# A change to a kernel

A Trainium2 kernel in Tile. Each change is traced through the code before it is run; then its result is given, and at the end why.

## The inputs

From the reference program:

~~~python
D_MODEL = 1024
BATCH = 1
SEQ = 512
DEPTH = 2
HEAD_DIM = 64
NSA_HEADS = 8
NSA_KV_GROUPS = 2
NSA_HPG = NSA_HEADS // NSA_KV_GROUPS
CMP_LEN = 32
CMP_STRIDE = 16
CMP_HIDDEN = 256
SEL_BLOCK = 64
SEL_TOPK = 16
WINDOW = 512
NSA_QBLOCK = 64
FORCE_BONUS = 1e4
GLA_HEADS = 4
GLA_DK = 32
GLA_DV = 64
GLA_RANK = 16
GLA_TAU = 16.0
GLA_CHUNK = 64
SG_GROUPS = 4
SG_CH = 64
SG_CHUNK = 128
NSA_W = NSA_HEADS * HEAD_DIM
GLA_W = GLA_HEADS * GLA_DV
SG_W = SG_GROUPS * SG_CH
D_MIX = NSA_W + GLA_W + SG_W
KV_W = NSA_KV_GROUPS * HEAD_DIM
IN_SIZES = (NSA_W, KV_W, KV_W, KV_W, KV_W, KV_W, KV_W, NSA_HEADS * 3,
            GLA_HEADS * GLA_DK, GLA_HEADS * GLA_DK, GLA_W, GLA_RANK, GLA_W, 2 * SG_W)
D_IN = sum(IN_SIZES)
D_FF = -(-8 * D_MODEL // (3 * 256)) * 256
ROPE_THETA = 10000.0
NORM_EPS = 1e-6
kernel_name = "hybrid_nsa_gla_gmlp_trunk"
_drawn_inputs = setup_inputs
def setup_inputs(seed: int = 0) -> dict:
    key = jax.random.key(seed)
    ks = jax.random.split(key, 32)
    L = DEPTH
    res = (2.0 * DEPTH) ** -0.5
    def nrm(k, shape, scale):
        return jax.random.normal(k, shape, jnp.float32) * scale
    def gain(k, shape):
        return 1.0 + nrm(k, shape, 0.02)
    return {
        "x": nrm(ks[0], (BATCH, SEQ, D_MODEL), 1.0),
        "attn_norm": gain(ks[1], (L, D_MODEL)),
        "w_in": nrm(ks[2], (L, D_MODEL, D_IN), D_MODEL ** -0.5),
        "cmp_pos_k": nrm(ks[3], (L, CMP_LEN, HEAD_DIM), 0.1),
        "cmp_w1_k": nrm(ks[4], (L, CMP_LEN * HEAD_DIM, CMP_HIDDEN), (CMP_LEN * HEAD_DIM) ** -0.5),
        "cmp_w2_k": nrm(ks[5], (L, CMP_HIDDEN, HEAD_DIM), CMP_HIDDEN ** -0.5),
        "cmp_pos_v": nrm(ks[6], (L, CMP_LEN, HEAD_DIM), 0.1),
        "cmp_w1_v": nrm(ks[7], (L, CMP_LEN * HEAD_DIM, CMP_HIDDEN), (CMP_LEN * HEAD_DIM) ** -0.5),
        "cmp_w2_v": nrm(ks[8], (L, CMP_HIDDEN, HEAD_DIM), CMP_HIDDEN ** -0.5),
        "gla_w_up": nrm(ks[9], (L, GLA_RANK, GLA_HEADS * GLA_DK), GLA_RANK ** -0.5),
        "gla_b_up": nrm(ks[10], (L, GLA_HEADS * GLA_DK), 0.1),
        "gla_norm": gain(ks[11], (L, GLA_DV)),
        "sg_ln_g": gain(ks[12], (L, SG_W)),
        "sg_ln_b": nrm(ks[13], (L, SG_W), 0.02),
        "sg_w": nrm(ks[14], (L, SG_GROUPS, SG_CHUNK, SG_CHUNK), SG_CHUNK ** -0.5),
        "sg_b": 1.0 + nrm(ks[15], (L, SG_GROUPS, SG_CHUNK), 0.1),
        "w_out": nrm(ks[16], (L, D_MIX, D_MODEL), D_MIX ** -0.5 * res),
        "ffn_norm": gain(ks[17], (L, D_MODEL)),
        "w_gate": nrm(ks[18], (L, D_MODEL, D_FF), D_MODEL ** -0.5),
        "w_up": nrm(ks[19], (L, D_MODEL, D_FF), D_MODEL ** -0.5),
        "w_down": nrm(ks[20], (L, D_FF, D_MODEL), D_FF ** -0.5 * res),
        "final_norm": gain(ks[21], (D_MODEL,)),
    }
def setup_inputs(seed=0):
    import zlib
    import numpy as np
    out = dict(_drawn_inputs(seed))
    spreads = {}
    factors = {'attn_norm': 4.717,
     'cmp_pos_k': 8.0,
     'cmp_pos_v': 12.782,
     'gla_b_up': 5.962,
     'gla_norm': 8.0,
     'sg_ln_g': 8.0,
     'sg_ln_b': 8.0,
     'ffn_norm': 4.949,
     'final_norm': 7.546}
    for name, (base, spread) in spreads.items():
        noise = np.random.default_rng([zlib.crc32(name.encode()), seed]).standard_normal(out[name].shape)
        drawn = base * np.exp(spread * noise) if base else spread * noise
        out[name] = __import__('jax').numpy.asarray(drawn.astype(out[name].dtype))
    for name, factor in factors.items():
        out[name] = (out[name] * factor).astype(out[name].dtype)
    return out
~~~

## The kernel

This version passes the check below. Parts that the changes do not touch are left out, as marked.

~~~python
import math
from contextlib import ExitStack
import numpy as np
import concourse.bass as bass
import concourse.tile as tile
from concourse import mybir
from concourse._compat import with_exitstack
F32 = mybir.dt.float32
F32R = mybir.dt.float32r
BF16 = mybir.dt.bfloat16
I32 = mybir.dt.int32
U8 = mybir.dt.uint8
AF = mybir.ActivationFunctionType
ALU = mybir.AluOpType
AX = mybir.AxisListType
P = 128
SEQ = 512
D = 1024
L = 2
KT = D // P
NT = SEQ // P
DFF = 2816
NF = DFF // P
H = 8
G = 2
HD = 64
NC_ = 31
GH = 4
DK = 32
DV = 64
EPS = 1e-6
NEG = -1e30
WPRI = 400
WU = (5, 2, 1)
EPRI = 600
EP = {}
JS = 3
XPOOL = (1,)
WPOOL = {}
WSITE = {}
XKP = ()
SORD = (3, 2, 1, 0)
TT = "tttt"
ATAGS = "gggggggg"
OT = "o"
P0B = (3, 3, 2, 2)
PREP = {(0, 0): (("q", 0), ("q", 1)), (0, 1): (("c", 0),), (0, 3): (("d", 0),), (1, 0): (("q", 2),), (2, 0): (("q", 3),), (2, 3): (("c", 1),),
        (4, 0): (("d", 1),)}
NBOTH = 2
ISP = (3, 1, 0)
ISA = (2,)
PBK = {"g": 2, "s": 3, "t": 2, "o": 1}
JG = ((0,), (1,), (2, 3))
BTAGS = "ggsssgto"
# ... lines 55 to 60 stand in the diff
def shape_constants():
    half = HD // 2
    inv = (1.0 / (np.float32(10000.0) ** (np.arange(half, dtype=np.float32) / np.float32(half)))).astype(np.float32)
    def rope_tab(pos):
        ang = (pos.astype(np.float32)[:, None] * inv[None, :]).astype(np.float32).astype(np.float64)
        c, s = np.cos(ang), np.sin(ang)
        return np.concatenate([c, c, -s, s], axis=1).astype(np.float32)
    tok = rope_tab(np.arange(SEQ)).reshape(NT, P, 2, HD).transpose(1, 2, 0, 3)
    rope = np.ascontiguousarray(tok).reshape(P, 2 * NT * HD)
    cend = np.arange(NC_) * 16 + 31
    ct = rope_tab(np.concatenate([cend, cend]))
    ropec = np.zeros((P, 2 * HD), np.float32)
    ropec[: 2 * NC_] = ct
    j = np.arange(P)
    i = np.arange(P)
    tsel = np.zeros((P, 9, P), np.float32)
    lmask = np.zeros((P, 7, 64), np.float32)
    for l, s in enumerate(LEVELS):
        for t in range(P):
            b = t // (2 * s) * (2 * s)
            m = b + s
            if t >= m:
                tsel[m : t + 1, l, t] = 1
            else:
                tsel[t + 1 : m, l, t] = 1
        up = np.array([b * 2 * s + s + r for b in range(P // (2 * s)) for r in range(s)])
        ub = up // (2 * s)
        lmask[:, l, :] = ((j[:, None] // (2 * s) == ub[None, :]) & (j[:, None] % (2 * s) < s)).astype(np.float32)
    tsel[:, 7, :] = j[:, None] > i[None, :]
    tsel[:, 8, :] = j[:, None] <= i[None, :]
    eye8 = np.eye(P, dtype=np.float32)
    masks8 = np.concatenate([lmask.reshape(P, 448), eye8], axis=1)
    t = np.arange(SEQ).reshape(NT, P)
    cm = np.zeros((P, NT, 32), np.float32)
    for n in range(NT):
        bad = (np.concatenate([cend, [10 ** 6]])[None, :] > t[n][:, None])
        cm[:, n, :] = np.where(bad, NEG, 0.0)
    mb = np.concatenate([np.eye(P), cm.reshape(P, -1)], axis=1).astype(np.float32)
    hones = np.zeros((P, GH), np.float32)
    for h in range(GH):
        hones[h * DK : (h + 1) * DK, h] = 1
    triu = (j[:, None] <= i[None, :]).astype(np.float32)
    fold = np.zeros((2, 64, 2 * NC_), np.float32)
    r31 = np.arange(NC_)
    fold[0, 0, :] = 1
    fold[0, 1 + r31, r31] = 1
    fold[0, 33 + r31, NC_ + r31] = 1
    fold[1, r31, r31] = 1
    fold[1, 32 + r31, NC_ + r31] = 1
    fold[1, 63, :] = 1
    fold = np.repeat(fold, 2, axis=1).transpose(1, 0, 2)
    cf = np.concatenate([rope, ropec, triu, hones,
                         np.ones((P, 1), np.float32), fold.reshape(P, -1)], axis=1).astype(np.float32)
    r64 = np.arange(64)
    am = np.zeros((64, SEQ), np.float32)
    am[:] = np.tile(np.where(i[None, :] < 2 * r64[:, None], MHI, np.where(i[None, :] == 2 * r64[:, None], 1.0, 0.0)), (1, NT))
    bb = np.zeros((64, P), np.float32)
    bb[r64, 2 * r64] = -MBIG / MHI
    bb[r64, 2 * r64 + 1] = -MBIG
    bm = np.zeros((64, 7, P), np.float32)
    for c in MDIAG:
        bm[:, c, :] = bb
    return {"am": am, "bm": bm.reshape(64, 7 * P), "eye": np.eye(P, dtype=np.float32), "cf": cf, "tsel": tsel.reshape(P, -1), "cm": np.concatenate([masks8, mb], axis=1).astype(np.float32)}
class K:
    pass
@with_exitstack
def trunk_kernel(ctx: ExitStack, tc: tile.TileContext, a, out):
    nc = tc.nc
    sq_d = 1.0 / D
    cp = ctx.enter_context(tc.tile_pool(name="cp", bufs=1))
    wp = ctx.enter_context(tc.tile_pool(name="wp", bufs=1))
    kp = ctx.enter_context(tc.tile_pool(name="kp", bufs=1))
    sm = ctx.enter_context(tc.tile_pool(name="sm", bufs=1))
    pp = ctx.enter_context(tc.tile_pool(name="pp", bufs=1, space=bass.MemoryType.PSUM))
    uid = [0]
    def nm(s):
        uid[0] += 1
        return f"{s}_{uid[0]}"
    PB = PBK
    banks = pp.tile([P, 8, 512], F32, name="banks")
# ... lines 141 to 145 left out
    def small(n, tag, bufs=4, dt=F32):
        return sm.tile([P, n], dt, tag=tag, name=nm(tag), bufs=bufs)
    sm.tile([P, 32], F32, name="pad_sm")
    ident = cp.tile([P, P], F32, name="ident")
# ... lines 150 to 173 left out
        cmr = wp.tile([P, 1024], F32, tag="raw", name="cmr", bufs=3)
# ... lines 175 to 188 left out
    q.dma_start(ident, a["eye"])
# ... lines 190 to 195 left out
    gtr = nc.tensor.transpose(gps0[:, 0:16], ga_raw, ident[0:16, 0:16])
# ... lines 197 to 200 left out
    def load_vectors():
# ... lines 202 to 209 left out
        nc.tensor.transpose(vps[:, 0:P], raw0[:, 0:P], ident)
# ... lines 211 to 221 left out
    xT = cp.tile([P, KT, SEQ], F32, name="xT")
# ... lines 223 to 247 left out
    def kt_tile():
        return kp.tile([P, 2, 2, SEQ], F32R, tag="kt", name=nm("kt"), bufs=6)
# ... lines 250 to 262 left out
            raw = wp.tile([P, 1024], F32, tag="raw", name=nm("raw"), bufs=3)
        loads(raw)
        return w_split(n, raw, pri, hl)
    def w_split(n, raw, pri=WPRI, hl=None):
        if hl is None:
            hl = wp.tile([P, 2, 1024], F32R, tag="hl", name=nm("hl"), bufs=4)
# ... lines 269 to 278 left out
        hl = w_unit(nk * w, loads, pri, raw, hl)
# ... lines 280 to 286 left out
    class Norm:
        def __init__(self):
            self.acc = sm.tile([P, SEQ], F32, tag="nacc", name=nm("nacc"), bufs=1)
            self.n = 0
        def add(self, src):
            if self.n == 0:
                nc.scalar.activation(self.acc, src, AF.Square)
            else:
                s = sm.tile([P, SEQ], F32, tag="nsq", name=nm("nsq"), bufs=1)
# ... lines 296 to 307 left out
        def broadcast(self):
            ps = psum("t")
            for t in range(NT):
                nc.tensor.transpose(ps[:, t * P : (t + 1) * P], self.r[:, t : t + 1].to_broadcast([P, P]), ident)
            rb = sm.tile([P, SEQ], F32, tag="rb", name=nm("rb"), bufs=1)
# ... lines 313 to 325 left out
    with tc.tile_pool(name="x0", bufs=1, reuse_waits="tile") as xp:
# ... lines 327 to 339 left out
        first = x_pair(0, 0, 256)
        er = []
        def e_load(q, k0):
            raw = xp.tile([P, D], F32, name=nm("er"))
            er.append((k0, 2, raw))
# ... lines 345 to 348 left out
        held = e_load(nc.sync, 2)
        tc.add_manual_dep(held.ins, first.ins.name, mybir.DependencyInfo(mybir.DependencyClass.Sync, mybir.DependencyReason.DATA),
                          reason="first loads alone")
        with tc.issue_after(held.ins):
# ... lines 353 to 358 left out
        def turn(n, m0, tag):
            ps = psum(tag)
            for m in range(2):
                for t in range(2):
                    nc.tensor.transpose(ps[:, (2 * m + t) * P : (2 * m + t + 1) * P], xs_[n][:, t, (m0 + m) * P : (m0 + m + 1) * P], ident)
            tk = slice(2 * n * P, (2 * n + 2) * P)
            hls = [[xkt[m0 // 2][:, m, s_, tk] for s_ in range(2)] for m in range(2)]
# ... lines 366 to 371 left out
            def keep():
                (nc.vector.tensor_copy if n else nc.scalar.copy)(xT[:, m0 : m0 + 2, tk], ps.rearrange("p (m t) -> p m t", m=2))
            return keep
        def weights(n):
            k0, nk, raw = er[n]
            hl = wp.tile([P, 2, 1024], F32R, tag="hl", name=nm("hl"), bufs=4)
# ... lines 378 to 381 left out
            eu.append((hl.rearrange("p s (k c) -> p s k c", k=2), k0, nk))
            return last
        pw = [psum("g") for _ in range(2)]
        with tc.issue_after(gtr.ins):
            keeps = [turn(0, 0, "s")]
        with tc.issue_after(his[0].ins):
            last = weights(0)
        for n in range(4):
            for p, q in ((0, 0), (1, 0), (0, 1)):
                for kk in range(2):
                    for t in range(2):
                        ins = nc.tensor.matmul(pw[t], xkt[n][:, kk, p, t * P : t * P + P], eu[n][0][:, q, kk, :],
                                               start=n == 0 and p + q + kk == 0, stop=n == 3 and q == 1 and kk == 1)
                with tc.issue_after(ins.ins):
                    if p + q == 0:
                        if n < 3:
                            keeps.append(turn(0, 2 * n + 2, "sst"[n]))
                            last = weights(n + 1)
                        else:
                            with tc.issue_after(los[0].ins):
                                sumsq(0)
                                sumsq(1)
                            keeps.append(turn(1, 0, "s"))
                    elif n == 3:
                        keeps.append(turn(1, 2 if p else 4, "os"[q]))
                        with tc.issue_after(his[0].ins):
# ... lines 408 to 410 left out
        with tc.issue_after(ins.ins):
            keeps.append(turn(1, 6, "s"))
# ... lines 413 to 424 left out
    class Ops:
        def __init__(self, gcols, kts, fp):
# ... lines 427 to 429 left out
            self.t = {5: kt_tile(), 6: kt_tile(), 7: fp.tile([P, 2, 2, SEQ], F32R, name=nm("op7"))}
        def at(self, i, kt, s_):
            if i in self.t:
                c = kt % 2 * 256
                return self.t[i][:, kt // 2, s_, c : c + 256]
            c = 256 if i in (3, 4) else 0
            return self.kts[(2 if i in (2, 4) else 0) + kt // 2][:, kt % 2, s_, c : c + 256]
        def need(self, i):
# ... lines 438 to 441 left out
            for kt in range(4):
# ... lines 443 to 446 left out
                a_, s_ = self.a[:, kt, :], self.s[:, kt, :]
                if i == 5:
                    nc.scalar.activation(a_, x21, AF.Copy, scale=g0)
                    stt(s_, x22, g1, a_, op0=ALU.mult, op1=ALU.subtract)
                    split_psum(hi, lo, s_)
                elif i == 6:
                    stt(s_, x11, g0, s_, op0=ALU.mult, op1=ALU.add)
                    turned(hi, lo, s_)
# ... lines 455 to 457 left out
                elif i == 0:
                    stt(s_, x12, g1, s_, op0=ALU.mult, op1=ALU.subtract)
                else:
                    turned(hi, lo, s_)
    def o_transposed(src, kt):
        for kk in range(2):
            ps = psum("t")
            for t in range(NT):
                nc.tensor.transpose(ps[:, t * P : (t + 1) * P], src[:, t, kk * P : (kk + 1) * P], ident)
            split_psum(kt[:, kk, 0, :], kt[:, kk, 1, :], ps)
    def mixer(l, norm, xkt, eu=None):
# ... lines 469 to 515 left out
        def units(c0, w, nks):
            us, k0 = [], 0
            for nk in nks:
                us.append((w_rows(w_in, k0 * P, nk, c0, w), k0, nk))
                k0 += nk
            return us
        with tc.tile_pool(name=f"mx{l}", bufs=1, reuse_waits="tile") as mp:
            def tmp(n=SEQ, dt=F32):
                return mp.tile([P, SEQ], dt, tag="tmp", name=nm("tmp"), bufs=6)[:, 0:n]
# ... lines 525 to 533 left out
            with tc.tile_pool(name=f"ma{l}", bufs=1, reuse_waits="tile") as ap:
                uv = ap.tile([P, NT, SEQ], F32, name=nm("uv"))
# ... lines 536 to 550 left out
                for g in range(4):
                    nc.tensor.transpose(wps[:, g * P : (g + 1) * P], wraw[:, g * P : (g + 1) * P], ident)
# ... lines 553 to 611 left out
                    raw = wp.tile([P, 1024], F32, tag="raw", name=nm("raw"), bufs=3)
# ... lines 613 to 626 left out
                def compressed(w_i):
# ... lines 628 to 642 left out
                    if w_i == 0:
# ... lines 644 to 655 left out
                        nc.tensor.transpose(kps[:, 0:62], kcd[0:62].rearrange("p a d -> p (a d)"), ident[0:62, 0:62])
# ... lines 657 to 697 left out
                def c1_units():
                    us, k0 = [], 0
                    for nk in (3, 3, 2):
# ... lines 701 to 706 left out
                        us.append((hl[:, :, 0 : nk * 296].rearrange("p s (k c) -> p s k c", k=nk), k0, nk))
# ... lines 708 to 711 left out
                def turn_ga(t):
                    nc.tensor.transpose(gps[0:17, t * P : (t + 1) * P], gas[t], ident)
# ... lines 714 to 734 left out
                ghl = [mp.tile([P, SEQ], F32R, tag="qr", name=nm("ghl"), bufs=4) for _ in range(2)]
                split_psum(ghl[0], ghl[1], gd)
                qkT = [mp.tile([P, SEQ], F32, tag="qr", name=nm("gqk"), bufs=4) for _ in range(2)]
# ... lines 738 to 769 left out
            with tc.tile_pool(name=f"mg{l}", bufs=1, reuse_waits="tile") as gp:
# ... lines 771 to 793 left out
                for n in range(2):
                    ats.append(gp.tile([P, GH, P], F32, name=nm("at")))
# ... lines 796 to 798 left out
                def logits(t, groups):
                    E = Es.get(t)
                    if E is None:
                        E = Es[t] = gp.tile([P, 9, P], F32, tag="E", name=nm("E"), bufs=2)
                    for n in groups:
# ... lines 804 to 807 left out
                        ins = nc.scalar.activation(E[:, c0:c1, :].rearrange("p l i -> p (l i)"), ps, AF.Exp, scale=1.0 / 16)
                    return ins
                def factors(t):
                    E = Es[t]
# ... lines 812 to 824 left out
                def diagonal(t):
                    for h in range(GH):
                        nc.scalar.activation(ats[t % 2][:, h, :], ident, AF.Copy, scale=diag[:, t, h : h + 1])
                def pick(t):
# ... lines 829 to 831 left out
                    for lv in reversed(range(2, 7)):
# ... lines 833 to 837 left out
                        ins = nc.vector.copy_predicated(av, mv, ps.rearrange("p h (b s) -> p h b s", s=s))
                    return ins
# ... lines 840 to 850 left out
                def carry(t):
                    E = Es[t]
                    kps = banks[:, 7, 0:P]
                    nc.tensor.transpose(kps, E[:, 7, :], ident)
# ... lines 855 to 866 left out
                with tc.issue_after(logits(0, (0, 1)).ins):
                    diagonal(0)
                factors(0)
                for t in range(NT):
# ... lines 871 to 886 left out
                    if t < NT - 1:
                        with tc.issue_after(picked.ins):
# ... lines 889 to 903 left out
            with tc.tile_pool(name=f"mt{l}", bufs=1, reuse_waits="tile") as tp_:
                km2 = [tp_.tile([P, 2, SEQ], F32R, name=nm("km2")) for _ in range(G)]
                km1 = [tp_.tile([P, 2, 7, P], F32R, name=nm("km1")) for _ in range(G)]
                qm1 = [tp_.tile([P, SEQ], F32R, name=nm("qm1")) for _ in range(GH)]
# ... lines 908 to 911 left out
                def prep_k(g, b):
                    kd = tmp()
                    c = (b * G + g) * HD
                    nc.vector.tensor_copy(kd.rearrange("p (t r d) -> p t r d", t=NT, r=2),
                                          kr[:, :, c : c + HD].unsqueeze(2).to_broadcast([P, NT, 2, HD]))
                    ps = psum("t")
                    for t in range(NT):
                        nc.tensor.transpose(ps[:, t * P : (t + 1) * P], kd[:, t * P : (t + 1) * P], ident)
                    hi = km2[g][64:128, b, :]
                    nc.scalar.copy(hi, ps[64:128, :])
                    nc.vector.tensor_tensor(km2[g][0:64, b, :], ps[64:128, :], hi.bitcast(F32), op=ALU.subtract)
                for g in range(G):
                    for b in range(2):
                        prep_k(g, b)
                    hi = km2[g][64:128].rearrange("p b (n c) -> p b n c", c=P)
# ... lines 927 to 932 left out
                def ev_q(t, ps):
                    q3 = ps.rearrange("p (h d) -> p h d", h=H)
                    rc = rq[:, t : t + 1]
                    t1 = mp.tile([P, SEQ], F32, tag="qr", name=nm("qr"), bufs=4)
                    t2 = tmp()
                    a1 = t1.rearrange("p (h d) -> p h d", h=H)
                    a2 = t2.rearrange("p (h d) -> p h d", h=H)
                    nc.vector.scalar_tensor_tensor(a1, q3, rc, cosb[:, t, :].unsqueeze(1).to_broadcast([P, H, 64]),
                                                   op0=ALU.mult, op1=ALU.mult)
                    nc.vector.scalar_tensor_tensor(a2[:, :, 0:32], q3[:, :, 32:64], rc,
                                                   sinb[:, t, 0:32].unsqueeze(1).to_broadcast([P, H, 32]),
                                                   op0=ALU.mult, op1=ALU.mult)
                    nc.vector.scalar_tensor_tensor(a2[:, :, 32:64], q3[:, :, 0:32], rc,
                                                   sinb[:, t, 32:64].unsqueeze(1).to_broadcast([P, H, 32]),
                                                   op0=ALU.mult, op1=ALU.mult)
                    (nc.vector if t == NT - 1 else nc.gpsimd).tensor_tensor(t1, t1, t2, op=ALU.add)
                    qrs.append(t1)
                site("q")
                proj_tok(units(C_Q, 512, (2, 2, 2, 2)), 512, ev_q, inside=lambda: o_transposed(osb, okt[2]))
                qst = [kp.tile([P, GH, SEQ], F32R, tag="kt", name=nm("qst"), bufs=6) for _ in range(G)]
                def prep_q(hp):
                    ps = psum("t")
                    for t in range(NT):
                        nc.tensor.transpose(ps[:, t * P : (t + 1) * P], qrs[t][:, hp * P : (hp + 1) * P], ident)
                    for hh in range(2):
                        hs = slice(64 * hh, 64 * hh + 64)
                        h = 2 * hp + hh
                        q_ = qst[h // GH][:, h % GH, :]
                        nc.scalar.copy(q_[0:64], ps[hs, :])
                        nc.vector.tensor_tensor(q_[64:128], ps[hs, :], q_[0:64].bitcast(F32), op=ALU.subtract)
                pcT, pcs = {}, {}
                def prep_c(g):
                    pc = tmp()
                    pc3 = pc.rearrange("p (a c) -> p a c", c=32)
                    for i2 in range(2):
                        cs = psum("s")
                        cv = cs.rearrange("p (a s c) -> p a s c", s=2, c=32)
                        for a_ in range(8):
                            i, h4 = 2 * i2 + a_ // 4, a_ % 4
                            qs = qst[g][:, h4, i * P : (i + 1) * P]
                            nc.tensor.matmul(cv[:, a_], qs, kcst[:, :, g, :], start=a_ == 0, stop=False, skip_group_check=True)
                        for b_ in range(2):
                            nc.tensor.matmul(cv[:, 4 * b_ : 4 * b_ + 4, 0, :], identb,
                                             cmask[:, 2 * i2 + b_, :].unsqueeze(1).to_broadcast([P, 4, 32]),
                                             start=False, stop=b_ == 1, skip_group_check=True)
                        pv = pc3[:, 8 * i2 : 8 * i2 + 8, :]
                        nc.scalar.copy(pv, cv[:, :, 0, :])
                        nc.vector.tensor_tensor(pv, pv, cv[:, :, 1, :], op=ALU.add)
                    nmx = small(16, "cnm", 2)
                    nc.vector.tensor_reduce(nmx, pc3, axis=AX.X, op=ALU.max)
                    nc.vector.tensor_scalar(nmx, nmx, -1e29, None, op0=ALU.max)
                    nc.vector.tensor_tensor(pc3, pc3, nmx.unsqueeze(2).to_broadcast([P, 16, 32]), op=ALU.subtract)
                    nc.scalar.activation(pc, pc, AF.Exp)
                    cd = small(16, "cd", 2)
                    nc.vector.tensor_reduce(cd, pc3, axis=AX.X, op=ALU.add)
                    nc.vector.tensor_scalar(cd, cd, 0.5, None, op0=ALU.max)
                    nc.vector.reciprocal(cd, cd)
                    gvw = gates.rearrange("p t (h b) -> p t h b", b=3)[:, :, g * GH : (g + 1) * GH, 0]
                    nc.vector.tensor_tensor(cd.rearrange("p (t h) -> p t h", t=NT), cd.rearrange("p (t h) -> p t h", t=NT),
                                            gvw, op=ALU.mult)
                    nc.vector.tensor_tensor(pc3, pc3, cd.unsqueeze(2).to_broadcast([P, 16, 32]), op=ALU.mult)
                    pcs[g] = pc
                def prep_d(g):
                    ps = psum("t")
                    for i in range(NT):
                        nc.tensor.transpose(ps[:, i * P : (i + 1) * P], pcs[g][:, i * P : (i + 1) * P], ident)
                    if g == 0:
                        pt = tp_.tile([P, 2, SEQ], F32R, name=nm("pcT"))
                        pt = [pt[:, 0, :], pt[:, 1, :]]
                    else:
                        pt = [mp.tile([P, SEQ], F32R, tag="qr", name=nm("pcT"), bufs=4) for _ in range(2)]
                    split_psum(pt[0], pt[1], ps)
                    pcT[g] = pt
                def prep(h, at):
                    for f, i in PREP.get((h, at), ()):
                        if f == "q":
                            prep_q(i)
                        elif f == "c":
                            prep_c(i)
                        else:
# ... lines 1013 to 1018 stand in the diff
                    kt = okt[hp // 2]
                    oc = tmp()
                    for hh in range(2):
                        h = 2 * hp + hh
                        g, h4 = h // GH, h % GH
                        prep(h, 0)
                        qa = qm1[h % GH]
                        for n in range(h, h + 2) if h < H - 1 else ():
                            if n == 0 or n > h:
                                load_q(n)
                        O = psum(OT[h % len(OT)])
                        first = True
                        for br in range(2):
                            if br == 1:
                                prep(h, 2)
                            if br == 0:
                                dens = [small(NT, "den", 4) for _ in range(2)]
                                both = []
                                for i in range(NBOTH):
                                    n = P * (i + 1)
                                    S = psum("s")
# ... lines 1040 to 1047 stand in the diff
                                    for b_ in range(2):
                                        p_ = tp_.tile([P, n], F32, tag=f"P{i}", name=nm("P"), bufs=P0B[i])
                                        nc.scalar.activation(p_, S3[:, b_], AF.Exp, bias=nmx[:, b_ : b_ + 1],
                                                             accum_out=dens[b_][:, i : i + 1])
                                        pb.append(p_)
                                    both.append(pb)
                            den = dens[br]
                            ps_ = [pb[br] for pb in both]
                            for i in range(NBOTH, NT):
                                n = P * (i + 1)
                                S = psum("s")
# ... lines 1059 to 1066 stand in the diff
                                nc.scalar.activation(p_, S[:, 0:n], AF.Exp, bias=nmx, accum_out=den[:, i : i + 1])
                                ps_.append(p_)
                            if br == 0:
                                prep(h, 1)
                            rc, rr = small(NT, "rc", 4), small(1, "rr", 4)
                            nc.vector.reciprocal(rc, den)
                            nc.gpsimd.tensor_tensor(rr, rc[:, 2:3], gates[:, 2:3, 3 * h + 1 + br], op=ALU.mult)
                            for i in SORD:
                                if i in ISP:
                                    nc.gpsimd.tensor_scalar(ps_[i], ps_[i], rc[:, i : i + 1], gates[:, i, 3 * h + 1 + br : 3 * h + 2 + br], op0=ALU.mult, op1=ALU.mult)
                                else:
                                    nc.scalar.activation(ps_[i], ps_[i], AF.Copy, scale=rr)
                            lhc = vcb[:, g, h4].rearrange("p s d -> p (s d)")
                            for js in (JG if h == 0 and br == 0 else JG[::-1]):
                                T = psum(TT[js[0]])
# ... lines 1082 to 1088 stand in the diff
                                    split_psum(pt[:, 0, :], pt[:, 1, :], T[:, 0:c])
                                else:
# ... lines 1091 to 1106 stand in the diff
                                    first = False
                                    c += n
                        prep(h, 3)
                        hs = slice(64 * hh, 64 * hh + 64)
                        ls = slice(64 - 64 * hh, 128 - 64 * hh)
                        if h == 0:
                            nc.tensor.matmul(O, lhc, pcT[g][0], start=False, stop=False)
                            nc.tensor.matmul(O, lhc, pcT[g][1], start=False, stop=True)
# ... lines 1115 to 1120 stand in the diff
        site("o%d" % k0)
        for mq in range(KT // 2):
            u = w_rows(a["w_out"][l], k0 * P, 4, mq * 256, 256)
            for b in range(2):
                ps = psum(tags[2 * mq + b])
                for kk in range(4):
                    o_ = okt[(k0 + kk) // 2]
                    mm3(ps, u[:, 0, kk, b * P : (b + 1) * P], u[:, 1, kk, b * P : (b + 1) * P],
                        o_[:, kk % 2, 0, :], o_[:, kk % 2, 1, :], kk == 0, kk == 3)
                residual_out(2 * mq + b, ps, g_ffn(l), kts, nrm, mq > 1)
        if nrm is not None:
            with tc.issue_after(last_hi[0].ins):
                for m in range(4, KT):
                    nrm.add(xT[:, m, :])
    def token_major(xt):
        for t in range(NT):
            for h in range(2):
                ps = psum("t")
                for m in range(4):
                    nc.tensor.transpose(ps[:, m * P : (m + 1) * P], xT[:, 4 * h + m, t * P : (t + 1) * P], ident)
                nc.scalar.copy(xt[:, t, h * 512 : (h + 1) * 512], ps)
    def down_tok(l, xt, fl, acts):
        for h in range(2):
            c = slice(h * 512, (h + 1) * 512)
            def two(k):
                def loads(raw):
                    n = 2 if fl[k + 1] == fl[k] + 1 else 1
                    for i in range(0, 2, n):
                        r0 = fl[k + i] * P
                        nc.sync.dma_start(raw[:, i * 512 : (i + n) * 512].rearrange("p (k c) -> p k c", k=n),
                                          a["w_down"][l][r0 : r0 + n * P, c].rearrange("(k p) c -> p k c", p=P))
                return w_unit(1024, loads).rearrange("p s (k c) -> p s k c", k=2)
            us = [two(k) for k in range(0, len(acts), 2)]
            for tp in range(2):
                ps = [psum(x) for x in ("tt", "ot", "to", "tt")[2 * h + tp]]
                for k, b in sorted(((k, b) for k in range(len(acts)) for b in range(2)), key=lambda i: i[0] + 2 * i[1]):
                    tk = slice((2 * tp + b) * P, (2 * tp + b + 1) * P)
                    u = us[k // 2][:, :, k % 2, :]
                    mm3(ps[b], acts[k][:, 0, tk], acts[k][:, 1, tk], u[:, 0], u[:, 1], k == 0, k == len(acts) - 1)
                for b in range(2):
                    nc.vector.tensor_tensor(xt[:, 2 * tp + b, c], xt[:, 2 * tp + b, c], ps[b], op=ALU.add)
    def finish(l, fp, xt, fl, acts, after):
        nk = len(acts)
        gf = fp.tile([P, D], F32, tag="act", name="gf", bufs=8)
        nc.scalar.dma_start(gf, a["final_norm"].rearrange("(o d) -> o d", o=1).to_broadcast([P, D]))
        us = []
        for k in range(nk):
            hl = kt_tile().rearrange("p a b c -> p a (b c)") if k < 2 else None
            raw = fp.tile([P, 1024], F32, tag="wy", name=nm("wy"), bufs=2) if k < 2 else None
            if k < 2:
                with tc.issue_after(after.ins):
                    us.append(w_rows(a["w_down"][l], fl[k] * P, 1, 0, D, 0, raw, hl)[:, :, 0, :])
            else:
                us.append(w_rows(a["w_down"][l], fl[k] * P, 1, 0, D, 0, raw, hl)[:, :, 0, :])
        for t in range(NT):
            tk = slice(t * P, (t + 1) * P)
            ps = [psum(x) for x in ("gg", "ss", "so", "tt")[t]]
            cuts = ((0, 512), (512, 1024)) if t < NT - 1 else ((0, 512), (512, 768), (768, 1024))
            nh = len(cuts)
            if nh == 3:
                ps.append(psum("s"))
            kh = [(k, h) for k in range(nk) for h in range(2)] if t < NT - 1 else [(k, h) for h in range(nh) for k in range(nk)]
            for k, h in kh:
                c0, c1 = cuts[h]
                u = us[k][:, :, c0:c1]
                mm3(ps[h][:, 0 : c1 - c0], acts[k][:, 0, tk], acts[k][:, 1, tk], u[:, 0], u[:, 1], k == 0, k == nk - 1)
            ss = small(NT, "nvar", 2)
            pre = small(NT, "nv", 2)[:, 0:1]
            ygt = [fp.tile([P, SEQ], F32, tag="ft", name=nm("yg"), bufs=6) for _ in range(2)]
            ys = ygt
            for h, (c0, c1) in enumerate(cuts):
                c = slice(c0, c1)
                y = xt[:, t, c]
                nc.vector.tensor_tensor(y, y, ps[h][:, 0 : c1 - c0], op=ALU.add)
                sq = fp.tile([P, SEQ], F32, tag="ft", name=nm("fsq"), bufs=6)
                nc.scalar.activation(sq[:, 0 : c1 - c0], y, AF.Square, accum_out=ss[:, h : h + 1])
                yg = ygt[c0 // 512][:, c0 % 512 : c0 % 512 + c1 - c0]
                (nc.vector if t == NT - 1 else nc.gpsimd).tensor_tensor(yg, y, gf[:, c], op=ALU.mult)
                if h < nh - 1:
                    nc.vector.tensor_scalar(pre, ss[:, 0:1], -0.5 * sq_d, -0.5 * EPS, op0=ALU.mult, op1=ALU.add) if h == 0 else \
# ... lines 1201 to 1206 left out
            nc.sync.dma_start(out[0, tk, 0:512], xt[:, t, 0:512])
            nc.vector.tensor_scalar(xt[:, t, 512:D], ys[1], r, None, op0=ALU.mult)
            nc.scalar.dma_start(out[0, tk, 512:D], xt[:, t, 512:D])
    def ffn(l, fp, norm, kts, ops, kts_next, nrm_next, g_next):
        site("ffn")
        HF = DFF // 2
        def t_():
            return fp.tile([P, SEQ], F32, tag="ft", name=nm("ft"), bufs=6)
        hp_, hn_, cc = small(NT, "rh", 2), small(NT, "rq", 2), small(NT, "cc", 2)
        zb0 = fp.tile([P, KT, SEQ], F32, name=nm("zb"))
# ... lines 1217 to 1224 left out
        def plain_block(fl):
            acts, rb = [], None
            steps = [5, 6, 7, 0]
            def through(pss):
# ... lines 1229 to 1234 left out
                act = fp.tile([P, 2, SEQ], F32R, tag="act", name=nm("act"), bufs=8)
                split_psum(act[:, 0, :], act[:, 1, :], ux)
                acts.append(act)
            for n, f in enumerate(fl):
                pss, us = [], []
                for mat, tag in (("w_gate", "g"), ("w_up", "s")):
                    u = w_rows(a[mat][l], 0, 8, f * P, P)
                    pss.append(psum(tag))
                    us.append(u)
# ... lines 1244 to 1246 left out
                for bk in ks:
# ... lines 1248 to 1253 left out
                    ins = mm3(pss[b], us[b][:, 0, k, :], us[b][:, 1, k, :], x_[:, k % 2, 0, :], x_[:, k % 2, 1, :], k == 0, k == KT - 1)
# ... lines 1255 to 1258 left out
                if n and steps:
                    ops.need(steps.pop(0))
            return acts
        def quads(mat, c0, w, copy, use, pri=WPRI):
# ... lines 1263 to 1270 left out
                    return wp.tile([P, 1024], F32, tag="raw", name=nm("raw"), bufs=3)
# ... lines 1272 to 1274 left out
            def plain(k0, half):
                us = []
                for u in range(2):
                    raw = raw_("raw", 3)
                    load(raw, k0, half, u)
                    us.append(view(w_split(2 * w, raw, pri)))
                return us
            def summed(k0, half, k1, half1, tag):
                raws, us = [], []
                for u in range(2):
# ... lines 1285 to 1287 left out
                    raws.append(raw)
                    us.append(view(w_split(2 * w, raw, pri)))
                return raws, us
            def product(i, us, ps, start, stop):
                for tt in range(2):
                    tk = slice(tt * P, (tt + 1) * P)
                    for kt in range(4):
                        u = us[kt // 2][:, :, kt % 2, :]
                        mm3(ps[tt][:, 0:w], ops.at(i, kt, 0)[:, tk], ops.at(i, kt, 1)[:, tk], u[:, 0], u[:, 1],
# ... lines 1297 to 1307 left out
            C = [psum(x) for x in "so"]
            X, us = summed(0, 0, 0, 1, "wx")
            product(5, us, C, True, True)
            yield
            Y, us = [], []
            for u in range(2):
# ... lines 1314 to 1317 left out
                Y.append(raw)
                us.append(view(w_split(2 * w, X[u], pri)))
# ... lines 1320 to 1325 left out
            with tc.high_priority(offset=EPRI):
                for tt in range(2):
                    use(2 + tt, 1, copy(2 + tt, 1, A[tt][:, 0:w]), C[tt][:, 0:w])
            yield
            us = [view(w_split(2 * w, Y[u], pri)) for u in range(2)]
            product(3, us, C, False, True)
            with tc.high_priority(offset=EPRI):
                for tt in range(2):
                    use(tt, 1, c12[tt], C[tt][:, 0:w])
            yield
            us = []
            for u in range(2):
# ... lines 1338 to 1341 left out
                us.append(view(w_split(2 * w, X[u], pri)))
# ... lines 1343 to 1373 left out
        def turned(n, half):
            f0, nb = parts[n]
            res = []
            for b in range(nb):
                ps = psum("tsto"[b])
                for t in range(NT):
                    nc.tensor.transpose(ps[:, t * P : (t + 1) * P], zb[:, 2 * t + half, b * P : (b + 1) * P], ident)
                act = fp.tile([P, 2, SEQ], F32R, tag="act", name=nm("act"), bufs=8)
                split_psum(act[:, 0, :], act[:, 1, :], ps)
                res.append(act)
# ... lines 1384 to 1404 left out
        for n, (f0, nb) in enumerate(parts):
# ... lines 1406 to 1437 left out
            for m in range(KT):
                e = early[m] if last and m < 2 else down_m(fl, acts, m, nb, w, last)
                ps = list(e)[-1]
                if last and m % 2 == 0:
                    kts_next.append(kt_tile())
# ... lines 1443 to 1460 left out
def kernel(**inputs):
# ... lines 1462 to 1471 left out
    out = nc.dram_tensor("out_0_dram", (1, SEQ, D), F32, kind="ExternalOutput").ap()
# ... lines 1473 to 1476 left out
~~~

## The check

Each version is built for the chip and then run in the instruction-level simulator with its race detector on. The run must end, and the outputs must be finite and agree with the reference within bounds. A version can fail by a data race, a semaphore race, a deadlock, NaN or inf, wrong values, a read of memory that it has not written, or a refusal by the build. The simulator fills memory that was never written with NaN and refuses most reads of bytes that still belong to an earlier tile. Tile gives a tile its slot at its first write; tiles of one tag take their slots in the order in which the code first writes them, while other ready work may be reordered; a deadlock over slots is found when the kernel is built.

## Change 1, to the kernel above

~~~diff
--- before.py
+++ after.py
@@ -55,6 +55,7 @@
 PARTS = ((0, 3), (3, 4), (7, 4))
 MBIG, MHI = 2.0 ** 48, 2.0 ** 78
 MDIAG = (1, 4, 5, 6)
+PIPE = (("T2", 0), ("S0", 1), ("S1", 1), ("S2", 1), ("T1", 0), ("S3", 1), ("C", 0), ("V2", 0), ("T0", 0), ("V1", 0), ("V0", 0))
 LEVELS = (64, 32, 16, 8, 4, 2, 1)
 C_Q, C_KC, C_VC, C_KS, C_GT, C_GQ, C_GV, C_GA, C_GR, C_UV = (
     0, 512, 640, 768, 1280, 1304, 1560, 1816, 1832, 2088)
@@ -1013,6 +1014,9 @@
                             prep_d(i)
                 def load_q(h):
                     (nc.gpsimd.tensor_copy if h > 1 else nc.scalar.copy)(qm1[h % GH][0:64], qst[h // GH][0:64, h % GH, :])
+                steps = {}
+                def step(key, ins):
+                    steps.setdefault(key, []).append(ins.ins)
                 for hp in range(H // 2):
                     if hp % 2 == 0:
                         okt[hp // 2] = kt_tile()
@@ -1040,8 +1044,8 @@
                                     S3 = S[:, 0 : 2 * n].rearrange("p (b k) -> p b k", b=2)
                                     tk = slice(i * P, (i + 1) * P)
                                     kd = km1[g][:, :, 0:2, :] if i else km1[g][:, :, 6, :]
-                                    nc.tensor.matmul(S3, qst[g][:, h4, tk], km2[g][:, :, 0:n], start=True, stop=False)
-                                    nc.tensor.matmul(S3, qa[:, tk], kd, start=False, stop=True)
+                                    step((f"S{i}", 2 * h), nc.tensor.matmul(S3, qst[g][:, h4, tk], km2[g][:, :, 0:n], start=True, stop=False))
+                                    step((f"S{i}", 2 * h), nc.tensor.matmul(S3, qa[:, tk], kd, start=False, stop=True))
                                     nmx = small(2, "nmx", 8)
                                     nc.vector.tensor_reduce(nmx, S3, axis=AX.X, op=ALU.max, negate=True)
                                     pb = []
@@ -1059,8 +1063,8 @@
                                 tk = slice(i * P, (i + 1) * P)
                                 kd = km1[g][:, br, 0:6, :]
                                 kd = kd.rearrange("p (n s) c -> p n s c", s=2)[:, :, 0, :] if i == 2 else kd.rearrange("p (o x) c -> p o x c", o=2)[:, :, 0:3:2, :]
-                                nc.tensor.matmul(S[:, 0:n], qst[g][:, h4, tk], km2[g][:, br, 0:n], start=True, stop=False)
-                                nc.tensor.matmul(S[:, 0:n], qa[:, tk], kd, start=False, stop=True)
+                                step((f"S{i}", 2 * h + br), nc.tensor.matmul(S[:, 0:n], qst[g][:, h4, tk], km2[g][:, br, 0:n], start=True, stop=False))
+                                step((f"S{i}", 2 * h + br), nc.tensor.matmul(S[:, 0:n], qa[:, tk], kd, start=False, stop=True))
                                 nmx = small(1, "nmx", 8)
                                 nc.vector.tensor_reduce(nmx, S[:, 0:n], axis=AX.X, op=ALU.max, negate=True)
                                 p_ = tp_.tile([P, n], F32, tag=f"P{i}", name=nm("P"), bufs=P0B[i])
@@ -1082,7 +1086,7 @@
                                 c = 0
                                 for j in js:
                                     for i in range(j, NT):
-                                        nc.tensor.transpose(T[:, c : c + P], ps_[i][:, j * P : (j + 1) * P], ident)
+                                        step((f"T{js[0]}", 2 * h + br), nc.tensor.transpose(T[:, c : c + P], ps_[i][:, j * P : (j + 1) * P], ident))
                                         c += P
                                 if js[0] < JS:
                                     pt = mp.tile([P, 2, c], F32R, tag="PT", name=nm("PT"), bufs=3)
@@ -1091,16 +1095,16 @@
                                     pf = mp.tile([P, c], F32, tag="PT", name=nm("PT"), bufs=3)
                                     nc.scalar.copy(pf, T[:, 0:c])
                                 if first and h > 0:
-                                    nc.tensor.matmul(O, lhc, pcT[g][0], start=True, stop=False)
-                                    nc.tensor.matmul(O, lhc, pcT[g][1], start=False, stop=False)
+                                    step(("C", 2 * h), nc.tensor.matmul(O, lhc, pcT[g][0], start=True, stop=False))
+                                    step(("C", 2 * h), nc.tensor.matmul(O, lhc, pcT[g][1], start=False, stop=False))
                                     first = False
                                 c = 0
                                 for j in js:
                                     n = SEQ - j * P
                                     lhs = vst[:, j, br, g].rearrange("p s d -> p (s d)")
                                     if js[0] < JS:
-                                        nc.tensor.matmul(O[:, j * P : SEQ], lhs, pt[:, 0, c : c + n], start=first, stop=False)
-                                        nc.tensor.matmul(O[:, j * P : SEQ], lhs, pt[:, 1, c : c + n], start=False, stop=h > 0 and br == 1 and j == 0)
+                                        step((f"V{js[0]}", 2 * h + br), nc.tensor.matmul(O[:, j * P : SEQ], lhs, pt[:, 0, c : c + n], start=first, stop=False))
+                                        step((f"V{js[0]}", 2 * h + br), nc.tensor.matmul(O[:, j * P : SEQ], lhs, pt[:, 1, c : c + n], start=False, stop=h > 0 and br == 1 and j == 0))
                                     else:
                                         nc.tensor.matmul(O[:, j * P : SEQ], lhs.bitcast(F32), pf[:, c : c + n],
                                                          start=False, stop=False)
@@ -1115,6 +1119,12 @@
                         nc.scalar.copy(oc[hs, :], O[ls, :])
                         nc.vector.tensor_tensor(oc[hs, :], oc[hs, :], O[hs, :], op=ALU.add)
                     split_psum(kt[:, hp % 2, 0, :], kt[:, hp % 2, 1, :], oc)
+                order = [(s_, u + lag) for u in range(-4, 2 * H + 4) for s_, lag in PIPE if (s_, u + lag) in steps]
+                for prev, then in zip(order, order[1:]):
+                    for later in steps[then]:
+                        for earlier in steps[prev]:
+                            tc.add_manual_dep(later, earlier.name, mybir.DependencyInfo(
+                                mybir.DependencyClass.NoSync, mybir.DependencyReason.DATA), reason="attention order")
             return okt
     def out_proj(l, okt, k0, kts, nrm, tags=None):
         tags = tags or ATAGS
~~~

### Trace

1. The diff, hunk by hunk.
 - Hunk 1 adds `PIPE`, eleven (step, lag) pairs. No buffer is touched.
 - Hunk 2 adds `steps` and `step(key, ins)`, which collects instructions under a key.
 - Hunk 3 tags the `S0`/`S1` matmuls with unit `2 * h` (`NBOTH = 2`, both branches in one "s" bank).
 - Hunk 4 tags `S2`/`S3` with unit `2 * h + br`.
 - Hunk 5 tags the transposes into `T` ("t" banks) as `T{js[0]}`.
 - Hunk 6 tags the two `pcT` matmuls into `O` as `C` (only for `h > 0`), and the value matmuls into `O` ("o" bank) as `V{js[0]}`.
 - Hunk 7 builds `order` from `PIPE` and adds a NoSync edge for every pair of neighbouring steps. No shape, operand or tile size changes.

2. Direction of the edge. The new call is `tc.add_manual_dep(later, earlier.name, ...)`. The kernel already has `tc.add_manual_dep(held.ins, first.ins.name, ...)` with the reason "first loads alone", where `held` has to follow `first`. So the first argument follows the named one, and `steps[then]` follows `steps[prev]`. The names say the same.

3. Instructions and operands. Is anything new issued? No: `step` appends `ins.ins` of calls that were already there. Every matmul and transpose keeps its arguments, so no operand rule, PSUM write or byte of space changes. `steps` is created once per mixer call, before the `hp` loop, so the layers do not mix. The old list variable `steps` in `plain_block` is another function's local.

4. The list `order`, by hand.
 - u=-1: lag 0 gives unit -1, absent. Lag 1 gives S0(0), S1(0), S2(0), S3(0).
 - u=0: T2(0); S0(1) and S1(1) are absent, since those keys carry only even units; S2(1); T1(0); S3(1); C(0) is absent, since h = 0 takes no `C`; V2(0); T0(0); V1(0); V0(0).
 - u=1: T2(1), S0(2), S1(2), S2(2), T1(1), S3(2), V2(1), T0(1), V1(1), V0(1).
 - u=2 adds C(2) after S3(3), before V2(2).
 - u=15, the last: T2, T1, V2, T0, V1, V0 of unit 15.
 The key numbers follow `js[0]`: group (2, 3) is T2/V2, because `JG = ((0,), (1,), (2, 3))`. `JS = 3`, so `js[0] < JS` holds for every group and the `pf` branch is never taken.

5. A middle trip, unit 4 (h=2, br=0). The code runs `JG[::-1]`: (2,3), then (1,), then (0,). Program order is T2, C, V2, T1, V1, T0, V0. The list asks T2, S0(5) absent, S1(5) absent, S2(5), T1, S3(5), C, V2, T0, V1, V0. Moving T1 ahead of C and V2, and T0 ahead of V1, contradicts nothing. The "t" rotation still sees T2, T1, T0; `O` still sees C, V2, V1, V0, with `start=True` on C first.

6. Do the advanced S steps starve? S2(u+1) fills a `P2` tile while `P2` of unit u is still live. `P0B = (3, 3, 2, 2)` gives two, and the tile of unit u-1 was last read by T2(u-1), earlier in the list. S0(2h+2) leads to two `P0` tiles: the third slot takes one, and the other needs the branch-0 tile of head h, read by T0(2h), earlier in the list than S0(2h+2). That closes.

7. Do S steps need something that comes late? S0(4) needs `qst` heads 2 and 3, from `prep_q(1)` at `PREP[(0, 0)]`, and `load_q(2)`, called at h=1. S0(8) needs `prep_q(2)` from (1, 0). C(2) needs `pcT[0]` from `prep_d(0)` at (0, 3), after unit 1's T steps in code order. `prep_c(1)` at (2, 3) takes "s" banks before S0(6); it reads `qst`, `kcst` and the mask, none of them products of V(5). These close.

8. The first trip, unit 0. The code has `for js in (JG if h == 0 and br == 0 else JG[::-1])`. For h=0, br=0 the groups run (0,), (1,), (2, 3). Program order is T0, V0, T1, V1, T2, V2. The list of step 4 asks V2(0), then V1(0), then V0(0). Is that only a scheduling preference, or does it meet an edge the other way?

9. The accumulator. At h=0, `first = True` and the `C` branch is skipped because `first and h > 0` is false. V0(0) begins with `nc.tensor.matmul(O[:, j * P : SEQ], lhs, pt[:, 0, c : c + n], start=first, ...)`: j=0, n=512, columns 0..511, `start=True`. V1(0) then writes `O[:, 128:512]` with `start=False`, and V2(0) writes 256:512 and 384:512. All overlap V0(0)'s output in one bank. Tile tracks write-after-write through its access history, so V1(0) follows V0(0) and V2(0) follows V1(0). The new edges say V1(0) follows V2(0), and V0(0) follows V1(0). V0(0) and V1(0) each have to follow the other: a cycle.

10. Could the tracked edge be absent because both are TensorE instructions? Between these two TensorE matmuls no semaphore is needed, but the order in the queue still has to be kept. The Trainium skill's PSUM page says that a `first_mm` matmul clears the bits of its whole bank over the quadrants written; V0(0) issued after V2(0) would throw partial sums away, so the order is a real dependence. A NoSync class on the new edge spares a semaphore but still constrains the schedule.

11. A second look at the same unit, through the "t" banks. T0(0) and T1(0) fill two; `PBK["t"] = 2`, so the third, T2(0), appears to land on T0(0)'s bank and follow its `split_psum`. The list has T2(0) before T1(0) before T0(0), the reverse again. The body of `psum` is left out, so this rests on rotation; step 9 does not need it.

12. Does another unit have the fault? Unit 1 (h=0, br=1) takes `JG[::-1]`, and its `first` is already False. V2(1), V1(1), V0(1) match the list. Only unit 0 is reversed, and it occurs in each layer's mixer.

13. Weighing. Operands, space and semaphores are untouched, and from unit 1 on the list agrees with the data flow. Unit 0 holds a contradiction that no schedule can satisfy: V0(0), V1(0) and V2(0) are tied forwards by `O` and backwards by the new edges. The scheduler should find no ready instruction among them, so a deadlock is expected when the kernel is built. Should the builder drop the data edge instead, V0(0)'s `start=True` would discard sums and give wrong values; that is the less likely form.

Verdict before the run: it deadlocks (chance of passing: 4 in 100).

### Result

The version deadlocked.

~~~text
DeadlockException: Deadlock detected!
Tile hl_472_3185 (needed by I-3186, InstTensorCopy from kernel.py::271) is waiting for a slot of tag 'hl' of pool 'wp' (bufs=4); all of that tag's slots are held by hl_447_3013, hl_450_3052, hl_454_3093, hl_456_3128.
Tile raw_477_3246 (needed by I-3247, InstDMACopy from kernel.py::278) is waiting for a slot of tag 'raw' of pool 'wp' (bufs=3); all of that tag's slots are held by raw_471_3183, raw_473_3188, raw_475_3241.
If the tiles on a line above must be live at the same time, raise bufs= for their tag or give some of them another tag.
  line 1483, in kernel: with _tile.TileContext(nc) as tc:
~~~

## Trying a fix

Step 9 found it. `hl_472_3185` and `raw_477_3246` likely only queue behind it: weight tiles such as `hl_447_3013` probably feed matmuls behind attention that never issue. A repair can let unit 0's labels follow its forward `JG` order, with `start=True` on V0(0) left where it is.

~~~diff
--- before.py
+++ after.py
@@ -1017,4 +1017,6 @@
                 steps = {}
                 def step(key, ins):
+                    if key[1] == 0 and key[0] in ('T0', 'T2', 'V0', 'V2'):
+                        key = (key[0][0] + str(2 - int(key[0][1])), 0)
                     steps.setdefault(key, []).append(ins.ins)
                 for hp in range(H // 2):
~~~

Unit 0 is now asked for T of (0,), S2(1), T of (1,), S3(1), V of (0,), T of (2, 3), V of (1,), V of (2, 3). That agrees with `O`, the two "t" banks and three `PT` slots. S2(1) waits on `prep_c(0)` for an "s" bank, which needs no unit 0 value step. Later units are unchanged. The remaining risk is a slot cycle through left-out lines that the first fault hid. Chance of passing: 87 in 100.

The patched version passed the check.

The run confirms that the build and the simulated check pass with unit 0's steps swapped into their forward order; the patched version was not run on a chip. It shows nothing of which weight tiles queued behind the cycle: that part of the cause guessed at left-out lines and says so. The try's sentence that S2(1) waits on `prep_c(0)` for an "s" bank rests on the left-out body of `psum`. If the three "s" banks rotate, S2(1) takes the bank of S3(0), and S3(1) the first bank of `prep_c(0)`; neither needs a value step of unit 0, so the patch stands. The patch cures the fault and drops no step or overlap of the change. Its swap is tied to the three groups of `JG`.

## Why change 1 failed

The rule comes from the code: an added order edge, NoSync or not, must agree with the write order that Tile tracks on `O`. In unit 0 the value matmul of group (0,) carries `start=first` over all 512 columns, and the other two groups add into its columns after it. `PIPE` asked for the groups in the opposite order. Before the change no manual edges ran among these matmuls.

On a chip. The build stops while the instructions are being ordered, so no program exists and nothing reaches a chip.

The trace in hindsight. Steps 8 and 9 decided it, with the edge direction from step 2. The patched version swaps the labels of groups (0,) and (2, 3) in unit 0, so both the T and the V steps run forwards there.

Step 6 is false in "was last read by T2(u-1)". From unit 1 on, the `P2` tile is transposed for j = 2, then 1, then 0, so its last reader is T0(u-1). That step still precedes S2(u+1) in the list, so the check closes all the same. Step 7 says that S0(4) needs `qst` heads 2 and 3, but unit 4 is h=2 and its matmul reads head 2 alone; `prep_q(1)` writes both, so nothing changes.

Step 11 rested on the left-out body of `psum`. The patched version removes that reversal together with the one on `O`, so the runs do not tell whether either would have deadlocked alone; the reversal on `O` is read from the printed code. Step 13's doubt, whether the builder would drop the data edge instead, is settled: the build deadlocked.

To carry over. When manual order edges are generated from one repeating table, compare the table, in every trip, with the program order of those steps that depend on each other through data, an accumulator or a reused buffer, above all a first trip whose loop runs in another order and holds the `start=True` matmul of a shared accumulator.
